# A change to a kernel

A Trainium2 kernel in Tile for eight cores. Each change is traced through the code before it is run; then its result is given, and at the end why.

## The inputs

From the reference program:

~~~python
D_MODEL = 1024
BATCH = 1
SEQ = 1024
DEPTH = 2
GRID_W = 64
CTX_LEN = 256
HEAD_DIM = 64
ROPE_THETA = 10000.0
EPS = 1e-6
ATTN_SCALE = HEAD_DIM ** -0.5
Q_BLOCK = 128
ATT_WIDTH = D_MODEL // 2
ATT_HEADS = ATT_WIDTH // HEAD_DIM
ATT_KV_HEADS = ATT_HEADS // 4
ATT_GROUP = ATT_HEADS // ATT_KV_HEADS
ATT_KV_WIDTH = ATT_KV_HEADS * HEAD_DIM
POOL_WINDOWS = (2, 4, 8, 16)
POOL_WIDTH = D_MODEL // 4
POOL_GROUP_DIM = POOL_WIDTH // len(POOL_WINDOWS)
NA_WIDTH = D_MODEL // 4
NA_HEADS = NA_WIDTH // HEAD_DIM
NA_KH_MAX = 8
NA_KW = 16
MIX_WIDTH = ATT_WIDTH + POOL_WIDTH + NA_WIDTH
IN_SPLITS = (ATT_WIDTH, ATT_KV_WIDTH, ATT_KV_WIDTH, ATT_WIDTH,
             POOL_WIDTH, POOL_WIDTH,
             NA_WIDTH, NA_WIDTH, NA_WIDTH, NA_WIDTH)
IN_OFFSETS = tuple(int(o) for o in np.cumsum((0,) + IN_SPLITS))
IN_WIDTH = IN_OFFSETS[-1]
SPLIT_POINTS = IN_OFFSETS[1:-1]
kernel_name = "hybrid_parallel_heads_diffusion_block"
_drawn_inputs = setup_float32
def setup_float32(seed: int = 0) -> dict:
    key = jax.random.key(0)
    ks = jax.random.split(key, 16)
    f32 = jnp.float32
    n = lambda k, shape: jax.random.normal(k, shape, f32)
    return {
        "x": n(ks[0], (BATCH, SEQ, D_MODEL)),
        "c": n(ks[1], (BATCH, D_MODEL)),
        "ctx": n(ks[2], (BATCH, CTX_LEN, D_MODEL)),
        "c_ctx": n(ks[3], (D_MODEL,)),
        "norm_gain": 1.0 + 0.02 * n(ks[4], (DEPTH, D_MODEL)),
        "w_mod": 0.5 * D_MODEL ** -0.5 * n(ks[5], (DEPTH, D_MODEL, 3 * D_MODEL)),
        "b_mod": 0.02 * n(ks[6], (DEPTH, 3 * D_MODEL)),
        "w_in": D_MODEL ** -0.5 * n(ks[7], (DEPTH, D_MODEL, IN_WIDTH)),
        "att_q_gain": 1.0 + 0.02 * n(ks[8], (DEPTH, HEAD_DIM)),
        "att_k_gain": 1.0 + 0.02 * n(ks[9], (DEPTH, HEAD_DIM)),
        "pool_w": POOL_GROUP_DIM ** -0.5 * n(ks[10], (DEPTH, len(POOL_WINDOWS), POOL_GROUP_DIM, POOL_GROUP_DIM)),
        "pool_scale": 1.0 + 0.02 * n(ks[11], (DEPTH, POOL_WIDTH)),
        "na_q_gain": 1.0 + 0.02 * n(ks[12], (DEPTH, HEAD_DIM)),
        "na_k_gain": 1.0 + 0.02 * n(ks[13], (DEPTH, HEAD_DIM)),
        "na_rpb": 0.1 * n(ks[14], (DEPTH, NA_HEADS, 2 * NA_KH_MAX - 1, 2 * NA_KW - 1)),
        "w_out": MIX_WIDTH ** -0.5 * n(ks[15], (DEPTH, MIX_WIDTH, D_MODEL)),
    }
def setup_float32(seed=0):
    import zlib
    import numpy as np
    out = dict(_drawn_inputs(seed))
    spreads = {}
    factors = {'ctx': 5.203,
     'norm_gain': 8.0,
     'b_mod': 4.77,
     'att_q_gain': 8.0,
     'att_k_gain': 8.0,
     'pool_scale': 8.0,
     'na_q_gain': 8.0,
     'na_k_gain': 8.0,
     'na_rpb': 28.187}
    for name, (base, spread) in spreads.items():
        noise = np.random.default_rng([zlib.crc32(name.encode()), seed]).standard_normal(out[name].shape)
        drawn = base * np.exp(spread * noise) if base else spread * noise
        out[name] = __import__('jax').numpy.asarray(drawn.astype(out[name].dtype))
    for name, factor in factors.items():
        out[name] = (out[name] * factor).astype(out[name].dtype)
    return out
def setup_inputs():
    return {k: jnp.asarray(v).astype(jnp.bfloat16) for k, v in setup_float32(0).items()}
~~~

## The kernel

This version passes the check below. Parts that the changes do not touch are left out, as marked.

~~~python
from contextlib import ExitStack
import numpy as np
import concourse.bass as bass
import concourse.tile as tile
from concourse import mybir
F32 = mybir.dt.float32
F16 = mybir.dt.float16
BF = mybir.dt.bfloat16
ACT = mybir.ActivationFunctionType
ALU = mybir.AluOpType
AX = mybir.AxisListType
GROUPS = [list(range(8))]
EPS = 1e-6
NEG = -30000.0
MARGIN = 640
RPB = 4 * 15 * 31
def input_shard_spec():
    c = ("core_a", "core_b", "hbm")
    return {
        "x": (None, c, None),
        "ctx": (None, c, None),
        "w_mod": (None, None, c),
        "b_mod": (None, c),
    }
def const_table():
    t = np.zeros((128, 512), np.float16)
    t[:, 0:128] = np.eye(128)
    for b in range(2):
        t[64 * b:64 * b + 64, 128 + 64 * b:192 + 64 * b] = 1.0
    for m in range(128):
        if m % 32 < 16:
            t[m + 16, 256 + m] = -1.0
        else:
            t[m - 16, 256 + m] = 1.0
    t[:, 384:512] = 1.0
    return t
def core_table():
    t = np.zeros((8, 128, 1280), np.float32)
    d = np.arange(128)
    inv = 10000.0 ** (-((d % 16).astype(np.float64)) / 16.0)
    for c in range(8):
        tok = 128 * c + np.arange(128)
        row, col = tok // 64, tok % 64
        pos = np.where(((d % 64) < 32)[:, None], row[None, :], col[None, :])
        ang = pos * inv[:, None]
        t[c, :, 0:128] = np.cos(ang)
        t[c, :, 128:160] = 1.0
        t[c, :, 160:288] = np.sin(ang)
        for j in range(2):
            for half in range(2):
                w = (2, 4, 8, 16)[2 * j + half]
                ps = slice(64 * half, 64 * half + 64)
                for n, base, seq, off in ((128, 128 * c, 1024, 0), (32, 32 * c, 256, 128)):
                    g = base + np.arange(n)
                    lo = np.maximum(g - w // 2, 0)
                    hi = np.minimum(g + w // 2 - 1, seq - 1)
                    t[c, ps, 320 + 160 * j + off:320 + 160 * j + off + n] = 1.0 / (hi - lo + 1)
        s = min(max(c - 2, 0), 3)
        r = 2 * c + np.arange(128) // 64
        qc = np.arange(128) % 64
        r0 = np.clip(r - 4, 0, 8)
        c0 = np.clip(qc - 8, 0, 48)
        kr = 2 * s + np.arange(640) // 64
        kc = np.arange(640) % 64
        ok = ((kr[None, :] >= r0[:, None]) & (kr[None, :] < r0[:, None] + 8)
              & (kc[None, :] >= c0[:, None]) & (kc[None, :] < c0[:, None] + 16))
        t[c, :, 640:1280] = np.where(ok, 0.0, NEG)
    return t.astype(np.float16)
def kernel(tc, ins, outs):
    nc = tc.nc
    with ExitStack() as es:
        Kernel(tc, nc, ins, outs, es).run()
class Kernel:
    def __init__(self, tc, nc, ins, outs, es):
        self.tc, self.nc, self.ins, self.outs = tc, nc, ins, outs
        self.p = es.enter_context(tc.sbuf_pool(name="per", bufs=1))
        self.w = es.enter_context(tc.sbuf_pool(name="wts", bufs=1))
        self.t = es.enter_context(tc.sbuf_pool(name="tmp", bufs=2))
        self.ps = es.enter_context(tc.psum_pool(name="ps", bufs=1))
    def sm(self, shape, dt=F32):
        return self.ps.tile(shape, dt, name="sm", tag="sm", bufs=3)
    def st(self, shape=(128, 2, 512), dt=F32):
        return self.ps.tile(list(shape), dt, name="st", tag="st", bufs=2)
    def ot(self, shape):
        return self.ps.tile(shape, F32, name="ot", tag="ot", bufs=1)
    def mm(self, out, l, r, start=True, stop=True, skip=False):
        return self.nc.tensor.matmul(out, lhsT=l, rhs=r, start=start, stop=stop, skip_group_check=skip)
    def load_weights(self, l):
        nc, w = self.nc, self.w
        wi = self.ins["w_in"][l].rearrange("(j p) n -> p j n", p=128)
        wo = self.ins["w_out"][l]
        def ld(name, a, b):
            t = w.tile([128, 8, b - a], BF, name=name, tag=name)
            nc.sync.dma_start(out=t[:], in_=wi[:, :, a:b])
            return t
        W = {}
        W["kva"] = ld("kva", 512, 768)
        W["kvn"] = ld("kvn", 2048, 2560)
        W["zbn"] = ld("zbn", 1280, 2048)
        W["aq"] = ld("aq", 0, 512)
        W["ag"] = ld("ag", 768, 1280)
        W["ng"] = ld("ng", 2560, 2816)
        o = w.tile([128, 8, 1024], BF, name="wo", tag="wo")
        nc.sync.dma_start(out=o[0:64, 0:4, :], in_=wo[0:256, :].rearrange("(i p) n -> p i n", p=64))
        nc.sync.dma_start(out=o[64:128, 0:4, :], in_=wo[256:512, :].rearrange("(i p) n -> p i n", p=64))
        nc.sync.dma_start(out=o[:, 4:8, :], in_=wo[512:1024, :].rearrange("(j p) n -> p j n", p=128))
        W["o"] = o
        return W
    def run(self):
        nc, tc, ins, p = self.nc, self.tc, self.ins, self.p
        nc.scalar.preload_act_table_set("natural_log_exp_and_others")
        CC = p.tile([128, 2, 8], BF, name="CC")
        nc.sync.dma_start(out=CC[:, 0, :], in_=ins["c"][0].rearrange("(p j) -> p j", j=8))
        nc.scalar.dma_start(out=CC[:, 1, :], in_=ins["c_ctx"].rearrange("(p j) -> p j", j=8))
        WM = []
        wm = p.tile([128, 8, 512], BF, name="wm0", tag="wm0")
        nc.sync.dma_start(out=wm[:, :, 0:384], in_=ins["w_mod"][0].rearrange("(p j) n -> p j n", j=8))
        WM.append(wm)
        XN = p.tile([128, 1024], BF, name="XN", tag="XN")
        CN = p.tile([32, 1024], BF, name="CN", tag="CN")
        SR = p.tile([34, 128], BF, name="SR")
        nc.scalar.dma_start(out=SR[16:22, :], in_=ins["b_mod"].rearrange("l (j p) -> (l j) p", p=128))
        CT = p.tile([128, 512], F16, name="CT")
        nc.scalar.dma_start(out=CT[:], in_=nc.inline_tensor(const_table(), name="constt")[:, :])
        nc.scalar.dma_start(out=XN[:], in_=ins["x"][0])
        nc.scalar.dma_start(out=CN[:], in_=ins["ctx"][0])
        nc.gpsimd.dma_start(out=SR[0:16, :], in_=ins["norm_gain"].rearrange("l (j p) -> (l j) p", p=128))
        nc.gpsimd.dma_start(out=SR[22:26, :], in_=ins["pool_scale"].rearrange("l (j p) -> (l j) p", p=128))
        for i, n in enumerate(("att_q_gain", "att_k_gain", "na_q_gain", "na_k_gain")):
            nc.gpsimd.dma_start(out=SR[26 + 2 * i:28 + 2 * i, :].rearrange("l (t d) -> l t d", t=2),
                                in_=ins[n][:, :].unsqueeze(1).to_broadcast([2, 2, 64]))
        self.I16, self.BO, self.ROT, self.ONE = CT[:, 0:128], CT[:, 128:256], CT[:, 256:384], CT[:, 384:512]
        pid = nc.partition_id()
        self.pid = pid
        self.s = (pid >= 3) + (pid >= 4) + (pid >= 5)
        ctab = nc.inline_tensor(core_table(), name="coret")
        TB = p.tile([128, 1280], F16, name="TB")
        nc.gpsimd.dma_start(out=TB[:], in_=ctab[bass.ds(pid, 1)].rearrange("o p f -> (o p) f"))
        self.COS, self.SIN, self.INV, self.MASK = TB[:, 0:160], TB[:, 160:320], TB[:, 320:640], TB[:, 640:1280]
        W = self.load_weights(0)
        wm = p.tile([128, 8, 384], BF, name="wm1")
        nc.sync.dma_start(out=wm[:], in_=ins["w_mod"][1].rearrange("(p j) n -> p j n", j=8))
        WM.append(wm)
        self.setup_bufs()
        SC0 = p.tile([128, 2, 8], F32, name="SC0")
        SC = p.tile([128, 8, 2], F16, name="SC")
        nc.scalar.activation(SC0[:], CC[:], ACT.Exp, scale=-1.0)
        nc.vector.tensor_scalar_add(SC0[:], SC0[:], 1.0)
        nc.vector.reciprocal(SC0[:], SC0[:])
        nc.vector.tensor_mul(SC[:].rearrange("p j v -> p v j"), CC[:], SC0[:])
        IB = p.tile([128, 128], BF, name="IB")
        nc.vector.tensor_copy(IB[:], self.I16)
        self.IB = IB
        SM = p.tile([128, 34], F32, name="SM")
        pt = self.sm([128, 34], BF)
        nc.tensor.transpose(pt[:], SR[:], IB[0:34, 0:34])
        nc.vector.tensor_copy(SM[:], pt[:])
        nc.vector.tensor_scalar_mul(SM[:, 26:28], SM[:, 26:28], 0.125)
        nc.vector.tensor_scalar_mul(SM[:, 30:32], SM[:, 30:32], 0.125)
        self.SM = SM
        MG = [self.mod(0, WM[0], SC)]
        XT = p.tile([128, 8, 160], F32, name="XT")
        self.XT = XT
        self.SSQ = self.ot([128, 160])
        for g in range(2):
            q = self.st([128, 4, 256], BF)
            for jj in range(4):
                j = 4 * g + jj
# ... lines 169 to 171 left out
            sq = self.t.tile([128, 4, 160], BF, name="sqs", bufs=2)
            nc.scalar.activation(sq[:], q[:, :, 0:160], ACT.Square)
            for jj in range(4):
                self.mm(self.SSQ[:], self.ONE, sq[:, jj, :], g == 0 and jj == 0, g == 1 and jj == 3)
        self.setup_bias()
        MG.append(None)
        for l in range(2):
            if l == 1:
                W = self.load_weights(1)
            self.layer(l, W, MG, WM, SC)
        self.final()
    def mod(self, l, wm, SC):
        nc, tc, p = self.nc, self.tc, self.p
        q = self.sm([128, 3, 2])
        for cc in range(3):
            for j in range(8):
                self.mm(q[:, cc, :], wm[:, j, cc * 128:cc * 128 + 128], SC[:, j, :], j == 0, j == 7)
        MP = p.tile([128, 6], F32, name=f"MP{l}")
        nc.vector.tensor_add(MP[:].rearrange("p (c v) -> p c v", v=2), q[:],
                             self.SM[:, 16 + 3 * l:19 + 3 * l].unsqueeze(2).to_broadcast([128, 3, 2]))
        MG = p.tile([128, 8, 6], F32, name=f"MG{l}")
        with tc.collective(replica_groups=GROUPS, shared_outs=[MG[:]], sems=1, stream=f"m{l}") as cc:
            inc = cc.remote_dma_broadcast_einops(MG[:], MP[:], remote_sem=cc.sems[0], repeat="R p f -> S p R f")
            cc.wait_inc(cc.sems[0], inc, acquire=[MG[:]])
        return MG
    def rstd(self, out, q, n, shape):
        nc = self.nc
        ln = self.t.tile(shape, F32, name="ln" + str(shape[1]))
        nc.scalar.activation(ln[:], q, ACT.Ln, scale=1.0 / n, bias=self.epsb[:, 0:1])
        nc.scalar.activation(out, ln[:], ACT.Exp, scale=-0.5)
    def setup_bufs(self):
        nc, p = self.nc, self.p
        self.epsb = p.tile([128, 1], F32, name="epsb")
        nc.vector.memset(self.epsb[:], EPS)
        self.KA = [p.tile([128, 8, 160], F16, name=f"KA{i}") for i in range(2)]
        self.QA = [p.tile([128, 4, 128], F16, name=f"QA{i}") for i in range(2)]
        self.QC = [p.tile([128, 4, 32], F16, name=f"QC{i}") for i in range(2)]
        self.KC = [p.tile([128, 256], F16, name=f"KC{i}") for i in range(2)]
        self.KN = [p.tile([128, 2, 896], F16, name=f"KN{i}") for i in range(2)]
        self.QZ = [p.tile([128, 2, 160], F16, name=f"QZ{i}") for i in range(2)]
        self.QM = [p.tile([128, 2, 160], F16, name=f"QM{i}") for i in range(2)]
        for k in range(2):
            o = slice(64, 128) if k == 0 else slice(0, 64)
            r = slice(64, 65) if k == 0 else slice(0, 1)
            for T, one in ((self.KA, 1), (self.KC, 1), (self.KN, 1), (self.QA, 0), (self.QC, 0), (self.QZ, 0), (self.QM, 0)):
                nc.vector.memset(T[k][o], 0.0)
                if one:
                    nc.vector.memset(T[k][r], 1.0)
        self.KP = p.tile([128, 3, 160], F16, name="KP")
        self.VP = p.tile([128, 6, 65], F16, name="VP")
        self.VPc = p.tile([32, 6, 65], F16, name="VPc")
        nc.vector.memset(self.VP[:], 1.0)
        nc.vector.memset(self.VPc[:], 1.0)
        self.KG = p.tile([128, 8, 2, 160], F16, name="KG")
        self.VG = p.tile([128, 8, 6, 65], F16, name="VG")
        self.VN = p.tile([128, 5, 4, 65], F16, name="VN")
        self.VC = p.tile([128, 2, 6, 65], F16, name="VC")
        self.Z = p.tile([128, 2, 192], F32, name="Z")
        self.ZE = p.tile([128, 2, 32], F16, name="ZE")
        self.ZG = p.tile([128, 10, 64], F16, name="ZG")
        nc.vector.memset(self.ZG[:, 0, :], 0.0)
        nc.vector.memset(self.ZG[:, 9, :], 0.0)
        self.Vd = [nc.dram_tensor(f"vctx{l}", [256, 390], F16) for l in range(2)]
        PW = p.tile([128, 2, 2, 128], BF, name="PW")
        nc.vector.memset(PW[:], 0.0)
        pw = self.ins["pool_w"].rearrange("l (j t) i o -> t i (l j) o", t=2)
        for h in range(2):
            nc.sync.dma_start(out=PW[64 * h:64 * h + 64, :, :, 64 * h:64 * h + 64].rearrange("p l j o -> p (l j) o"), in_=pw[h])
        self.PW = PW
    def setup_bias(self):
        nc, p = self.nc, self.p
        wd = 2 * MARGIN + 2 * RPB
        scr = nc.dram_tensor("rpbs", [64, wd], BF)
        z = p.tile([64, MARGIN], BF, name="zrow")
        nc.vector.memset(z[:], 0.0)
        nc.sync.dma_start(out=scr[:, 0:MARGIN], in_=z[:])
        nc.sync.dma_start(out=scr[:, MARGIN + 2 * RPB:wd], in_=z[:])
        nc.sync.dma_start(out=scr[:, MARGIN:MARGIN + 2 * RPB],
                          in_=self.ins["na_rpb"].rearrange("l h a b -> (l h a b)").unsqueeze(0).to_broadcast([64, 2 * RPB]))
        e = (self.s - self.pid) * 62
        self.RAW = []
        for l in range(2):
            raw = p.tile([128, 4, 15, 64], BF, name=f"braw{l}")
            for rr in range(2):
                src = bass.AP(tensor=scr, offset=e + (MARGIN + l * RPB + (7 - rr) * 31 + 15),
                              ap=[[wd - 1, 64], [31, 55], [1, 64]])
                nc.sync.dma_start(out=raw[64 * rr:64 * rr + 64].rearrange("p h a b -> p (h a) b")[:, 0:55, :], in_=src)
            self.RAW.append(raw)
    def bias(self, l):
        nc = self.nc
        B = self.p.tile([128, 4, 640], F16, name="BIAS", tag="BIAS")
        for h in range(4):
            nc.gpsimd.tensor_add(B[:, h, :], self.RAW[l][:, h, 0:10, :].rearrange("p a b -> p (a b)"), self.MASK)
        return B
    def layer(self, l, W, MG, WM, SC):
        nc, tc, p, t = self.nc, self.tc, self.p, self.t
        SM, XT = self.SM, self.XT
        ctxq = l == 0
        TW = 160 if ctxq else 128
        mg = MG[l][:].rearrange("p r (c v) -> p (r c) v", v=2)
        rs = t.tile([128, 160], F32, name="rsx", bufs=1)
        self.rstd(rs[:], self.SSQ[:], 1024, [128, 160])
        Aa = t.tile([128, 8, 2], F32, name="Aa", bufs=1)
        nc.vector.scalar_tensor_tensor(Aa[:], mg[:, 8:16, :], 1.0, SM[:, 8 * l:8 * l + 8].unsqueeze(2).to_broadcast([128, 8, 2]),
                                       op0=ALU.add, op1=ALU.mult)
        H = p.tile([128, 8, 160], F16, name="H")
        for g in range(4):
            hn = t.tile([128, 2, 160], F32, name="hn", bufs=2)
            nc.vector.tensor_mul(hn[:], XT[:, 2 * g:2 * g + 2, :], rs[:].unsqueeze(1).to_broadcast([128, 2, 160]))
            for jj in range(2):
                j = 2 * g + jj
                nc.vector.tensor_scalar(H[:, j, 0:128], hn[:, jj, 0:128], Aa[:, j, 0:1], mg[:, j, 0:1], op0=ALU.mult, op1=ALU.add)
                nc.scalar.activation(H[:, j, 128:160], hn[:, jj, 128:160], ACT.Identity, scale=Aa[:, j, 1:2], bias=mg[:, j, 1:2])
        def proj(out, wt, tw):
            for j in range(8):
                self.mm(out, wt(j), H[:, j, 0:tw], j == 0, j == 7)
        def proj2(out, w, i, tw):
            for j in range(8):
                for k in range(2):
                    c0 = 64 * i + 256 * k
                    self.mm(out[64 * k:64 * k + 64], w[:, j, c0:c0 + 64], H[:, j, 0:tw], j == 0, j == 7)
        def qknorm(raw, q, tag, sh):
            sq = t.tile([128] + sh, BF, name="sq" + tag, bufs=1)
            nc.scalar.activation(sq[:], raw, ACT.Square)
            f = sq[:].rearrange("p b c f -> p (b c) f") if len(sh) == 3 else sq[:]
            qf = [q[:, b, c, :] for b in range(sh[0]) for c in range(sh[1])] if len(sh) == 3 else [q[:, c, :] for c in range(sh[0])]
            for c, o in enumerate(qf):
                self.mm(o, self.BO, f[:, c, :])
            r = t.tile([128] + sh, F32, name="rs" + tag, bufs=1)
            nc.scalar.activation(r[:], q, ACT.Ln, scale=1.0 / 64, bias=self.epsb[:, 0:1])
            nc.scalar.activation(r[:], r[:], ACT.Exp, scale=-0.5)
            return r
        gcol = {n: SM[:, 26 + 2 * i + l:27 + 2 * i + l] for i, n in enumerate(("aq", "ak", "nq", "nk"))}
        lo, hi, full = slice(0, 64), slice(64, 128), slice(0, 128)
        KA, QA, KN, QZ, QM, QC, KC = self.KA, self.QA, self.KN, self.QZ, self.QM, self.QC, self.KC
        souts = [KA[0][lo], KA[1][hi], self.KG[:], self.VG[:], self.ZG[:, 1:9, :]]
        with tc.collective(replica_groups=GROUPS, shared_outs=souts + [self.Vd[l][:, :]], sems=6, stream=f"l{l}") as cc:
# ... lines 309 to 313 left out
            kn = t.tile([128, 160], F16, name="kn", bufs=1)
# ... lines 315 to 317 left out
            k1 = t.tile([128, 160], F16, name="kt1", bufs=1)
            k2 = t.tile([128, 160], F16, name="kt2", bufs=1)
            nc.vector.tensor_mul(k1[:], kn[:], self.COS)
            nc.vector.tensor_mul(k2[:], kr[:], self.SIN)
            nc.vector.tensor_add(self.KP[:, 0, :], k1[:], k2[:])
            i0 = cc.remote_dma_broadcast_einops(KA[0][lo], self.KP[lo, 0, :], remote_sem=sem[0], repeat="R p f -> S p R f")
            i1 = cc.remote_dma_broadcast_einops(KA[1][hi], self.KP[hi, 0, :], remote_sem=sem[1], repeat="R p f -> S p R f")
            kq = self.sm([128, 2, 160])
            for c in range(2):
                proj(kq[:, c, :], lambda j: W["kvn"][:, j, 128 * c:128 * c + 128], 160)
# ... lines 328 to 332 left out
            for j in range(8):
                self.mm(vx[:, 0:128], H[:, j, 0:128], W["kva"][:, j, 128:256], j == 0, j == 7)
            for j in range(8):
                self.mm(vx[:, 128:384], H[:, j, 0:128], W["kvn"][:, j, 256:512], j == 0, j == 7)
            nc.vector.tensor_copy(self.VP[:, :, 0:64], vx[:].rearrange("p (h d) -> p h d", d=64))
            i3 = cc.remote_dma_broadcast_einops(self.VG[:].rearrange("p r h d -> p r (h d)"), self.VP[:].rearrange("p h d -> p (h d)"),
                                                remote_sem=sem[3], repeat="R p f -> S p R f")
            vc = self.sm([32, 384])
            for j in range(8):
                self.mm(vc[:, 0:128], H[:, j, 128:160], W["kva"][:, j, 128:256], j == 0, j == 7)
# ... lines 343 to 350 left out
            Z = self.Z
# ... lines 352 to 358 left out
            i5 = cc.remote_dma_broadcast_einops(self.ZG[:, 1:9, :], self.ZE[:].rearrange("p c f -> p (c f)"), remote_sem=sem[5],
                                                repeat="R p f -> S p R f")
            cc.wait_inc(sem[0], i0, acquire=[KA[0][lo]])
            cc.wait_inc(sem[1], i1, acquire=[KA[1][hi]])
            cc.wait_inc(sem[2], i2, acquire=[self.KG[:]])
            cc.wait_inc(sem[3], i3, acquire=[self.VG[:]])
# ... lines 365 to 374 left out
        qn = t.tile([128, 2, 2, TW], F16, name="qn", bufs=1)
        for b in range(2):
            nc.vector.scalar_tensor_tensor(qn[:, b], v3(qq)[:, b, 0:2], gcol["aq"], r[:, b, 0:2], op0=ALU.mult, op1=ALU.mult)
        for k, rows in ((0, lo), (1, hi)):
# ... lines 379 to 385 left out
        t1 = t.tile([128, 4, TW], F16, name="rt1", bufs=1)
        t2 = t.tile([128, 2, 2, TW], F16, name="rt2", bufs=1)
# ... lines 388 to 390 left out
        t2f = t2[:].rearrange("p a b f -> p (a b) f")
        for k, rows in ((0, lo), (1, hi)):
            nc.vector.tensor_add(QA[k][rows], t1[rows, :, 0:128], t2f[rows, :, 0:128])
            if ctxq:
                nc.gpsimd.tensor_add(QC[k][rows], t1[rows, :, 128:160], t2f[rows, :, 128:160])
        G = t.tile([128, 8, 160], F32, name="G", bufs=1)
        GE = t.tile([128, 8, 160], F32, name="GE", bufs=1)
        SG = t.tile([128, 8, 160], BF, name="SG", bufs=1)
        for g0, g1 in ((0, 3), (3, 6), (6, 8)):
            q = self.sm([128, 3, 160])
            for c in range(g0, g1):
                if c < 4:
# ... lines 403 to 411 left out
        nc.scalar.activation(e, g, ACT.Exp, scale=-1.0)
        nc.scalar.activation(e, e, ACT.Ln, bias=1.0)
        nc.scalar.activation(e, e, ACT.Exp, scale=-1.0)
        nc.gpsimd.tensor_mul(SG[:, :, 0:TW], g, e)
        s = self.s
        for k, rows in ((0, lo), (1, hi)):
            nc.vector.tensor_copy(KC[k][rows, :].rearrange("p (r f) -> p r f", r=8), KA[k][rows, :, 128:160])
        for k, rows in ((0, lo), (1, hi)):
            nc.gpsimd.tensor_copy(KN[k][rows, :, 0:640].rearrange("p c (r f) -> p r c f", r=5),
                                  self.KG[rows, bass.ds(s, 5), :, 0:128])
            nc.gpsimd.tensor_copy(KN[k][rows, :, 640:896].rearrange("p c (r f) -> p r c f", r=8),
                                  self.KG[rows, :, :, 128:160])
        nc.gpsimd.dma_start(out=self.VC[:].rearrange("p c h d -> p c (h d)"), in_=self.Vd[l][:, :].rearrange("(c p) f -> p c f", p=128))
        self.B = self.bias(l)
        nc.gpsimd.tensor_copy(self.VN[:], self.VG[:, bass.ds(s, 5), 2:6, :])
        MIX = t.tile([128, 8, 160], BF, name="MIX", bufs=1)
# ... lines 428 to 431 left out
        self.ON = t.tile([128, 4, 2, 64], F16, name="ON", bufs=1)
# ... lines 433 to 444 left out
        if l == 1:
            self.XO = p.tile([128, 8, 128], BF, name="XO", tag="XN")
        else:
            self.SSQ = self.ot([128, 160])
        for n in range(8):
# ... lines 450 to 453 left out
            if l == 0:
                nc.vector.scalar_tensor_tensor(XT[:, n, 0:128], y[:, 0:128], mg[:, 16 + n, 0:1], XT[:, n, 0:128], op0=ALU.mult, op1=ALU.add)
                nc.vector.scalar_tensor_tensor(XT[:, n, 128:160], y[:, 128:160], mg[:, 16 + n, 1:2], XT[:, n, 128:160], op0=ALU.mult, op1=ALU.add)
                sq = self.t.tile([128, 160], BF, name="sqx", bufs=3)
                nc.scalar.activation(sq[:], XT[:, n, :], ACT.Square)
                self.mm(self.SSQ[:], self.ONE, sq[:], n == 0, n == 7)
            else:
                nc.vector.scalar_tensor_tensor(self.XO[:, n, :], y[:, 0:128], mg[:, 16 + n, 0:1], XT[:, n, 0:128], op0=ALU.mult, op1=ALU.add)
    def att_max(self, k):
        nc, t = self.nc, self.t
        rows = (slice(0, 64), slice(64, 128))[k]
        mrow = (slice(64, 65), slice(0, 1))[k]
        QA, KA, KC = self.QA[k], self.KA[k], self.KC[k]
        MX = t.tile([128, 4, 2], F32, name="MX", bufs=2)
        NM = t.tile([128, 4], F16, name="NM", bufs=2)
        for ip in range(2):
            for i in (2 * ip, 2 * ip + 1):
                S = self.st()
                for half in range(2):
                    self.mm(S[:, half, :], QA[rows, i, :], KA[rows, 4 * half:4 * half + 4, 0:128])
                nc.vector.tensor_reduce(MX[:, i, 0:1], S[:], axis=AX.XY, op=ALU.max)
            q = self.sm([128, 2, 256])
            for ii in range(2):
                self.mm(q[:, ii, :], QA[rows, 2 * ip + ii, :], KC[rows, :])
            nc.vector.tensor_reduce(MX[:, 2 * ip:2 * ip + 2, 1:2], q[:], axis=AX.X, op=ALU.max)
        nc.vector.tensor_reduce(NM[:], MX[:], axis=AX.X, op=ALU.max, negate=True)
        q = self.sm([128, 4, 128])
        for i in range(4):
            self.mm(q[mrow, i, :], NM[:, i:i + 1], self.I16)
        nc.scalar.copy(QA[mrow], q[mrow])
    def att_pv(self, k):
        nc, t = self.nc, self.t
        QA, KA, KC = self.QA[k], self.KA[k], self.KC[k]
        O = self.ot([128, 4, 65])
        for cp in range(5):
            S = self.st()
# ... lines 490 to 493 left out
            PT = t.tile([128, 2, 512], F16, name="PT", bufs=3)
# ... lines 495 to 500 left out
        rc = t.tile([128, 4], F32, name="rc")
        nc.vector.reciprocal(rc[:], O[:, :, 64])
        nc.vector.tensor_mul(self.ON[:, :, k, :], O[:, :, 0:64], rc[:].unsqueeze(2).to_broadcast([128, 4, 64]))
    def pool_branch(self, l, Z, SG, MIX, ctxq):
        nc, t = self.nc, self.t
        pid = self.pid
# ... lines 507 to 512 left out
        S = [t.tile([128, 2, 192], F32, name=f"S{i}", bufs=1) for i in range(4)]
# ... lines 514 to 517 left out
        PL = t.tile([128, 2, 160], F16, name="PL", bufs=1)
        PF = t.tile([128, 2, 160], F32, name="PF", bufs=1)
# ... lines 520 to 534 left out
    def ctx_attention(self, SG, MIX):
        nc, t = self.nc, self.t
        QC, KC, KN, QZ, QM = self.QC, self.KC, self.KN, self.QZ, self.QM
        rows2 = (slice(0, 64), slice(64, 128))
        mrow = (slice(64, 65), slice(0, 1))
        NC = t.tile([128, 3], F16, name="NCm", bufs=1)
# ... lines 541 to 559 left out
        P1 = t.tile([128, 2, 2, 128], F16, name="P1", bufs=1)
# ... lines 561 to 565 left out
        P2 = t.tile([128, 4, 2, 32], F16, name="P2", bufs=1)
        nc.scalar.activation(P2[:], q[:], ACT.Exp)
        OC = t.tile([128, 2, 2, 64], F16, name="OC", bufs=1)
        O = self.sm([128, 2, 65])
# ... lines 570 to 572 left out
        rc = t.tile([128, 3], F32, name="rcc", bufs=1)
        nc.vector.reciprocal(rc[:, 0:2], O[:, :, 64])
        nc.vector.tensor_mul(OC[:, 0], O[:, :, 0:64], rc[:, 0:2].unsqueeze(2).to_broadcast([128, 2, 64]))
        O = self.sm([128, 65])
# ... lines 577 to 589 left out
    def na_max(self):
        nc, t = self.nc, self.t
        KN, QZ, QM, B = self.KN, self.QZ, self.QM, self.B
        mrow = (slice(64, 65), slice(0, 1))
        MX = t.tile([128, 4, 2], F32, name="MXN", bufs=1)
        NM = t.tile([128, 4], F16, name="NMN", bufs=1)
        for h in range(4):
            k, j = h % 2, h // 2
            q = self.sm([128, 512])
            self.mm(q[:], QZ[k][:, j, 0:128], KN[k][:, j, 0:512], True, False)
            self.mm(q[:], self.I16, B[:, h, 0:512], False, True)
            nc.vector.tensor_reduce(MX[:, h, 0:1], q[:], axis=AX.X, op=ALU.max)
            q = self.sm([128, 384])
            self.mm(q[:], QZ[k][:, j, 0:128], KN[k][:, j, 512:896], True, False, skip=True)
            self.mm(q[:, 0:128], self.I16, B[:, h, 512:640], False, True, skip=True)
            nc.vector.tensor_reduce(MX[:, h, 1:2], q[:], axis=AX.X, op=ALU.max)
        nc.vector.tensor_reduce(NM[:], MX[:], axis=AX.X, op=ALU.max, negate=True)
        for k in range(2):
            q = self.sm([128, 2, 128])
# ... lines 609 to 611 left out
    def na_attention(self, SG, MIX):
        nc, t = self.nc, self.t
        KN, QZ, QM, B = self.KN, self.QZ, self.QM, self.B
        O = self.ot([128, 4, 65])
        for h in range(4):
            k, j = h % 2, h // 2
            S = self.st()
            for c in range(7):
                o = S[:, c // 4, 128 * (c % 4):128 * (c % 4) + 128]
                self.mm(o, KN[k][:, j, 128 * c:128 * c + 128], QM[k][:, j, 0:128], True, c >= 5)
                if c < 5:
                    self.mm(o, B[:, h, 128 * c:128 * c + 128], self.I16, False, True)
            PT = t.tile([128, 2, 512], F16, name="PT", bufs=3)
# ... lines 625 to 629 left out
        rc = t.tile([128, 4], F32, name="rcn", bufs=1)
        nc.vector.reciprocal(rc[:], O[:, :, 64])
        ON = t.tile([128, 4, 64], F16, name="ONN", bufs=1)
# ... lines 633 to 637 left out
    def final(self):
        nc, tc, p = self.nc, self.tc, self.p
        YO = p.tile([128, 1024], BF, name="YO", tag="CN")
        OG = [(self.w, self.p)[h].tile([128, 8, 512], BF, name=f"OG{h}", tag=("kvn", "wm0")[h]) for h in range(2)]
        out = self.outs[0][0].rearrange("(r p) f -> p r f", p=128)
        with tc.collective(replica_groups=GROUPS, shared_outs=[OG[0][:], OG[1][:]], sems=2, stream="out") as cc:
            incs = []
            for h in range(2):
                q = self.sm([128, 4, 128], BF)
                for j in range(4):
                    nc.tensor.transpose(q[:, j, :], self.XO[:, 4 * h + j, :], self.IB[:])
                c0 = 512 * h
                nc.scalar.copy(YO[:, c0:c0 + 512], q[:].rearrange("p a b -> p (a b)"))
                incs.append(cc.remote_dma_broadcast_einops(OG[h][:], YO[:, c0:c0 + 512], remote_sem=cc.sems[h],
                                                           repeat="R p f -> S p R f"))
            for h in range(2):
                c0 = 512 * h
                cc.wait_inc(cc.sems[h], incs[h], acquire=[OG[h][:]])
        for h in range(2):
            c0 = 512 * h
            nc.sync.dma_start(out=out[:, :, c0:c0 + 512], in_=OG[h][:])
~~~

## The check

Each version is built for the chip and then run in the instruction-level simulator with its race detector on. The run must end, and the outputs must be finite and agree with the reference within bounds. A version can fail by a data race, a semaphore race, a deadlock, NaN or inf, wrong values, a read of memory that it has not written, or a refusal by the build. The simulator fills memory that was never written with NaN and refuses most reads of bytes that still belong to an earlier tile. Tile gives a tile its slot at its first write; tiles of one tag take their slots in the order in which the code first writes them, while other ready work may be reordered; a deadlock over slots is found when the kernel is built.

## Change 1, to the kernel above

~~~diff
--- before.py
+++ after.py
@@ -12,7 +12,9 @@
 GROUPS = [list(range(8))]
 EPS = 1e-6
 NEG = -30000.0
-MARGIN = 640
+MARGIN = 512
+SHIFT = 434
+RAWN = SHIFT + 186 + 3 * 465 + 9 * 31 + 64
 RPB = 4 * 15 * 31
 def input_shard_spec():
     c = ("core_a", "core_b", "hbm")
@@ -85,27 +87,28 @@
         return self.ps.tile(shape, F32, name="ot", tag="ot", bufs=1)
     def mm(self, out, l, r, start=True, stop=True, skip=False):
         return self.nc.tensor.matmul(out, lhsT=l, rhs=r, start=start, stop=stop, skip_group_check=skip)
-    def load_weights(self, l):
+    def after(self, inst, dep, sync=True):
+        cls = mybir.DependencyClass.Sync if sync else mybir.DependencyClass.NoSync
+        self.tc.add_manual_dep(inst.ins, dep.ins.name, mybir.DependencyInfo(cls, mybir.DependencyReason.DATA), reason="order of loads")
+    def load_w(self, W, l, names, dep=None):
         nc, w = self.nc, self.w
         wi = self.ins["w_in"][l].rearrange("(j p) n -> p j n", p=128)
         wo = self.ins["w_out"][l]
-        def ld(name, a, b):
-            t = w.tile([128, 8, b - a], BF, name=name, tag=name)
-            nc.sync.dma_start(out=t[:], in_=wi[:, :, a:b])
-            return t
-        W = {}
-        W["kva"] = ld("kva", 512, 768)
-        W["kvn"] = ld("kvn", 2048, 2560)
-        W["zbn"] = ld("zbn", 1280, 2048)
-        W["aq"] = ld("aq", 0, 512)
-        W["ag"] = ld("ag", 768, 1280)
-        W["ng"] = ld("ng", 2560, 2816)
-        o = w.tile([128, 8, 1024], BF, name="wo", tag="wo")
-        nc.sync.dma_start(out=o[0:64, 0:4, :], in_=wo[0:256, :].rearrange("(i p) n -> p i n", p=64))
-        nc.sync.dma_start(out=o[64:128, 0:4, :], in_=wo[256:512, :].rearrange("(i p) n -> p i n", p=64))
-        nc.sync.dma_start(out=o[:, 4:8, :], in_=wo[512:1024, :].rearrange("(j p) n -> p j n", p=128))
-        W["o"] = o
-        return W
+        span = {"kva": (512, 768), "kvn": (2048, 2560), "zbn": (1280, 2048), "aq": (0, 512), "ag": (768, 1280), "ng": (2560, 2816)}
+        for name in names:
+            if name == "o":
+                o = w.tile([128, 8, 1024], BF, name="wo", tag="wo")
+                ds = [nc.sync.dma_start(out=o[0:64, 0:4, :], in_=wo[0:256, :].rearrange("(i p) n -> p i n", p=64)),
+                      nc.sync.dma_start(out=o[64:128, 0:4, :], in_=wo[256:512, :].rearrange("(i p) n -> p i n", p=64)),
+                      nc.sync.dma_start(out=o[:, 4:8, :], in_=wo[512:1024, :].rearrange("(j p) n -> p j n", p=128))]
+            else:
+                a, b = span[name]
+                o = w.tile([128, 8, b - a], BF, name=name, tag=name)
+                ds = [nc.sync.dma_start(out=o[:], in_=wi[:, :, a:b])]
+            W[name] = o
+            if dep is not None:
+                for d in ds:
+                    self.after(d, dep)
     def run(self):
         nc, tc, ins, p = self.nc, self.tc, self.ins, self.p
         nc.scalar.preload_act_table_set("natural_log_exp_and_others")
@@ -118,16 +121,17 @@
         WM.append(wm)
         XN = p.tile([128, 1024], BF, name="XN", tag="XN")
         CN = p.tile([32, 1024], BF, name="CN", tag="CN")
-        SR = p.tile([34, 128], BF, name="SR")
-        nc.scalar.dma_start(out=SR[16:22, :], in_=ins["b_mod"].rearrange("l (j p) -> (l j) p", p=128))
+        SRa = p.tile([22, 128], BF, name="SRa")
+        SRb = p.tile([12, 128], BF, name="SRb")
+        nc.scalar.dma_start(out=SRa[16:22, :], in_=ins["b_mod"].rearrange("l (j p) -> (l j) p", p=128))
         CT = p.tile([128, 512], F16, name="CT")
         nc.scalar.dma_start(out=CT[:], in_=nc.inline_tensor(const_table(), name="constt")[:, :])
         nc.scalar.dma_start(out=XN[:], in_=ins["x"][0])
         nc.scalar.dma_start(out=CN[:], in_=ins["ctx"][0])
-        nc.gpsimd.dma_start(out=SR[0:16, :], in_=ins["norm_gain"].rearrange("l (j p) -> (l j) p", p=128))
-        nc.gpsimd.dma_start(out=SR[22:26, :], in_=ins["pool_scale"].rearrange("l (j p) -> (l j) p", p=128))
+        nc.gpsimd.dma_start(out=SRa[0:16, :], in_=ins["norm_gain"].rearrange("l (j p) -> (l j) p", p=128))
+        nc.gpsimd.dma_start(out=SRb[0:4, :], in_=ins["pool_scale"].rearrange("l (j p) -> (l j) p", p=128))
         for i, n in enumerate(("att_q_gain", "att_k_gain", "na_q_gain", "na_k_gain")):
-            nc.gpsimd.dma_start(out=SR[26 + 2 * i:28 + 2 * i, :].rearrange("l (t d) -> l t d", t=2),
+            nc.gpsimd.dma_start(out=SRb[4 + 2 * i:6 + 2 * i, :].rearrange("l (t d) -> l t d", t=2),
                                 in_=ins[n][:, :].unsqueeze(1).to_broadcast([2, 2, 64]))
         self.I16, self.BO, self.ROT, self.ONE = CT[:, 0:128], CT[:, 128:256], CT[:, 256:384], CT[:, 384:512]
         pid = nc.partition_id()
@@ -137,11 +141,10 @@
         TB = p.tile([128, 1280], F16, name="TB")
         nc.gpsimd.dma_start(out=TB[:], in_=ctab[bass.ds(pid, 1)].rearrange("o p f -> (o p) f"))
         self.COS, self.SIN, self.INV, self.MASK = TB[:, 0:160], TB[:, 160:320], TB[:, 320:640], TB[:, 640:1280]
-        W = self.load_weights(0)
-        wm = p.tile([128, 8, 384], BF, name="wm1")
-        nc.sync.dma_start(out=wm[:], in_=ins["w_mod"][1].rearrange("(p j) n -> p j n", j=8))
-        WM.append(wm)
-        self.setup_bufs()
+        W = {}
+        self.load_w(W, 0, ["kva"])
+        self.epsb = p.tile([128, 1], F32, name="epsb")
+        nc.vector.memset(self.epsb[:], EPS)
         SC0 = p.tile([128, 2, 8], F32, name="SC0")
         SC = p.tile([128, 8, 2], F16, name="SC")
         nc.scalar.activation(SC0[:], CC[:], ACT.Exp, scale=-1.0)
@@ -152,13 +155,12 @@
         nc.vector.tensor_copy(IB[:], self.I16)
         self.IB = IB
         SM = p.tile([128, 34], F32, name="SM")
-        pt = self.sm([128, 34], BF)
-        nc.tensor.transpose(pt[:], SR[:], IB[0:34, 0:34])
-        nc.vector.tensor_copy(SM[:], pt[:])
-        nc.vector.tensor_scalar_mul(SM[:, 26:28], SM[:, 26:28], 0.125)
-        nc.vector.tensor_scalar_mul(SM[:, 30:32], SM[:, 30:32], 0.125)
+        pt = self.sm([128, 22], BF)
+        nc.tensor.transpose(pt[:], SRa[:], IB[0:22, 0:22])
+        nc.vector.tensor_copy(SM[:, 0:22], pt[:])
         self.SM = SM
         MG = [self.mod(0, WM[0], SC)]
+        self.load_w(W, 0, ["kvn", "zbn", "aq"], self.mp)
         XT = p.tile([128, 8, 160], F32, name="XT")
         self.XT = XT
         self.SSQ = self.ot([128, 160])
@@ -173,12 +175,16 @@
             nc.scalar.activation(sq[:], q[:, :, 0:160], ACT.Square)
             for jj in range(4):
                 self.mm(self.SSQ[:], self.ONE, sq[:, jj, :], g == 0 and jj == 0, g == 1 and jj == 3)
-        self.setup_bias()
+        pt = self.sm([128, 12], BF)
+        nc.tensor.transpose(pt[:], SRb[:], IB[0:12, 0:12])
+        nc.vector.tensor_copy(SM[:, 22:34], pt[:])
+        nc.vector.tensor_scalar_mul(SM[:, 26:28], SM[:, 26:28], 0.125)
+        nc.vector.tensor_scalar_mul(SM[:, 30:32], SM[:, 30:32], 0.125)
+        self.setup_bufs()
         MG.append(None)
+        self.W1 = {}
         for l in range(2):
-            if l == 1:
-                W = self.load_weights(1)
-            self.layer(l, W, MG, WM, SC)
+            self.layer(l, W if l == 0 else self.W1, MG, WM, SC)
         self.final()
     def mod(self, l, wm, SC):
         nc, tc, p = self.nc, self.tc, self.p
@@ -187,7 +193,7 @@
             for j in range(8):
                 self.mm(q[:, cc, :], wm[:, j, cc * 128:cc * 128 + 128], SC[:, j, :], j == 0, j == 7)
         MP = p.tile([128, 6], F32, name=f"MP{l}")
-        nc.vector.tensor_add(MP[:].rearrange("p (c v) -> p c v", v=2), q[:],
+        self.mp = nc.vector.tensor_add(MP[:].rearrange("p (c v) -> p c v", v=2), q[:],
                              self.SM[:, 16 + 3 * l:19 + 3 * l].unsqueeze(2).to_broadcast([128, 3, 2]))
         MG = p.tile([128, 8, 6], F32, name=f"MG{l}")
         with tc.collective(replica_groups=GROUPS, shared_outs=[MG[:]], sems=1, stream=f"m{l}") as cc:
@@ -201,8 +207,6 @@
         nc.scalar.activation(out, ln[:], ACT.Exp, scale=-0.5)
     def setup_bufs(self):
         nc, p = self.nc, self.p
-        self.epsb = p.tile([128, 1], F32, name="epsb")
-        nc.vector.memset(self.epsb[:], EPS)
         self.KA = [p.tile([128, 8, 160], F16, name=f"KA{i}") for i in range(2)]
         self.QA = [p.tile([128, 4, 128], F16, name=f"QA{i}") for i in range(2)]
         self.QC = [p.tile([128, 4, 32], F16, name=f"QC{i}") for i in range(2)]
@@ -212,16 +216,15 @@
         self.QM = [p.tile([128, 2, 160], F16, name=f"QM{i}") for i in range(2)]
         for k in range(2):
             o = slice(64, 128) if k == 0 else slice(0, 64)
-            r = slice(64, 65) if k == 0 else slice(0, 1)
-            for T, one in ((self.KA, 1), (self.KC, 1), (self.KN, 1), (self.QA, 0), (self.QC, 0), (self.QZ, 0), (self.QM, 0)):
+            for T in (self.KA, self.KC, self.KN):
+                nc.gpsimd.memset(T[k][o], 1.0)
+            for T in (self.QA, self.QC, self.QZ, self.QM):
                 nc.vector.memset(T[k][o], 0.0)
-                if one:
-                    nc.vector.memset(T[k][r], 1.0)
         self.KP = p.tile([128, 3, 160], F16, name="KP")
         self.VP = p.tile([128, 6, 65], F16, name="VP")
         self.VPc = p.tile([32, 6, 65], F16, name="VPc")
-        nc.vector.memset(self.VP[:], 1.0)
-        nc.vector.memset(self.VPc[:], 1.0)
+        nc.vector.memset(self.VP[:, :, 64:65], 1.0)
+        nc.vector.memset(self.VPc[:, :, 64:65], 1.0)
         self.KG = p.tile([128, 8, 2, 160], F16, name="KG")
         self.VG = p.tile([128, 8, 6, 65], F16, name="VG")
         self.VN = p.tile([128, 5, 4, 65], F16, name="VN")
@@ -236,32 +239,33 @@
         nc.vector.memset(PW[:], 0.0)
         pw = self.ins["pool_w"].rearrange("l (j t) i o -> t i (l j) o", t=2)
         for h in range(2):
-            nc.sync.dma_start(out=PW[64 * h:64 * h + 64, :, :, 64 * h:64 * h + 64].rearrange("p l j o -> p (l j) o"), in_=pw[h])
+            nc.gpsimd.dma_start(out=PW[64 * h:64 * h + 64, :, :, 64 * h:64 * h + 64].rearrange("p l j o -> p (l j) o"), in_=pw[h])
         self.PW = PW
-    def setup_bias(self):
+        wd = 2 * MARGIN + 2 * RPB
+        self.scr = nc.dram_tensor("rpbs", [1, wd], BF)
+        z = p.tile([1, MARGIN], BF, name="zrow")
+        nc.vector.memset(z[:], 0.0)
+        nc.gpsimd.dma_start(out=self.scr[:, 0:MARGIN], in_=z[:])
+        nc.gpsimd.dma_start(out=self.scr[:, MARGIN + 2 * RPB:wd], in_=z[:])
+        nc.gpsimd.dma_start(out=self.scr[:, MARGIN:MARGIN + 2 * RPB],
+                            in_=self.ins["na_rpb"].rearrange("l h a b -> (l h a b)").unsqueeze(0))
+    def load_bias(self, dep):
         nc, p = self.nc, self.p
-        wd = 2 * MARGIN + 2 * RPB
-        scr = nc.dram_tensor("rpbs", [64, wd], BF)
-        z = p.tile([64, MARGIN], BF, name="zrow")
-        nc.vector.memset(z[:], 0.0)
-        nc.sync.dma_start(out=scr[:, 0:MARGIN], in_=z[:])
-        nc.sync.dma_start(out=scr[:, MARGIN + 2 * RPB:wd], in_=z[:])
-        nc.sync.dma_start(out=scr[:, MARGIN:MARGIN + 2 * RPB],
-                          in_=self.ins["na_rpb"].rearrange("l h a b -> (l h a b)").unsqueeze(0).to_broadcast([64, 2 * RPB]))
-        e = (self.s - self.pid) * 62
         self.RAW = []
         for l in range(2):
-            raw = p.tile([128, 4, 15, 64], BF, name=f"braw{l}")
-            for rr in range(2):
-                src = bass.AP(tensor=scr, offset=e + (MARGIN + l * RPB + (7 - rr) * 31 + 15),
-                              ap=[[wd - 1, 64], [31, 55], [1, 64]])
-                nc.sync.dma_start(out=raw[64 * rr:64 * rr + 64].rearrange("p h a b -> p (h a) b")[:, 0:55, :], in_=src)
+            raw = p.tile([128, RAWN], BF, name=f"braw{l}")
+            src = bass.AP(tensor=self.scr, offset=MARGIN + l * RPB + 7 * 31 + 15 - SHIFT, ap=[[-31, 2], [-1, 64], [1, RAWN]])
+            self.after(nc.sync.dma_start(out=raw[:], in_=src), dep)
             self.RAW.append(raw)
     def bias(self, l):
         nc = self.nc
         B = self.p.tile([128, 4, 640], F16, name="BIAS", tag="BIAS")
+        e = (self.s - self.pid) * 62 + SHIFT
+        r = self.RAW[l]
         for h in range(4):
-            nc.gpsimd.tensor_add(B[:, h, :], self.RAW[l][:, h, 0:10, :].rearrange("p a b -> p (a b)"), self.MASK)
+            win = r[:, bass.ds(e + h * 465, 9 * 31 + 64)]
+            src = bass.AP(tensor=win.tensor, offset=win.offset, ap=[win.ap[0], [31, 10], [1, 64]])
+            nc.gpsimd.tensor_add(B[:, h, :].rearrange("p (a b) -> p a b", b=64), src, self.MASK.rearrange("p (a b) -> p a b", b=64))
         return B
     def layer(self, l, W, MG, WM, SC):
         nc, tc, p, t = self.nc, self.tc, self.p, self.t
@@ -275,13 +279,15 @@
         nc.vector.scalar_tensor_tensor(Aa[:], mg[:, 8:16, :], 1.0, SM[:, 8 * l:8 * l + 8].unsqueeze(2).to_broadcast([128, 8, 2]),
                                        op0=ALU.add, op1=ALU.mult)
         H = p.tile([128, 8, 160], F16, name="H")
+        hn = t.tile([128, 8, 160], F32, name="G", tag="G", bufs=1)
         for g in range(4):
-            hn = t.tile([128, 2, 160], F32, name="hn", bufs=2)
-            nc.vector.tensor_mul(hn[:], XT[:, 2 * g:2 * g + 2, :], rs[:].unsqueeze(1).to_broadcast([128, 2, 160]))
-            for jj in range(2):
-                j = 2 * g + jj
-                nc.vector.tensor_scalar(H[:, j, 0:128], hn[:, jj, 0:128], Aa[:, j, 0:1], mg[:, j, 0:1], op0=ALU.mult, op1=ALU.add)
-                nc.scalar.activation(H[:, j, 128:160], hn[:, jj, 128:160], ACT.Identity, scale=Aa[:, j, 1:2], bias=mg[:, j, 1:2])
+            nc.vector.tensor_mul(hn[:, 2 * g:2 * g + 2, :], XT[:, 2 * g:2 * g + 2, :], rs[:].unsqueeze(1).to_broadcast([128, 2, 160]))
+        for j in range(8):
+            if j in (3, 6):
+                nc.scalar.activation(H[:, j, 0:128], hn[:, j, 0:128], ACT.Identity, scale=Aa[:, j, 0:1], bias=mg[:, j, 0:1])
+            else:
+                nc.vector.tensor_scalar(H[:, j, 0:128], hn[:, j, 0:128], Aa[:, j, 0:1], mg[:, j, 0:1], op0=ALU.mult, op1=ALU.add)
+            nc.scalar.activation(H[:, j, 128:160], hn[:, j, 128:160], ACT.Identity, scale=Aa[:, j, 1:2], bias=mg[:, j, 1:2])
         def proj(out, wt, tw):
             for j in range(8):
                 self.mm(out, wt(j), H[:, j, 0:tw], j == 0, j == 7)
@@ -319,7 +325,9 @@
             k2 = t.tile([128, 160], F16, name="kt2", bufs=1)
             nc.vector.tensor_mul(k1[:], kn[:], self.COS)
             nc.vector.tensor_mul(k2[:], kr[:], self.SIN)
-            nc.vector.tensor_add(self.KP[:, 0, :], k1[:], k2[:])
+            kadd = nc.vector.tensor_add(self.KP[:, 0, :], k1[:], k2[:])
+            if l == 0:
+                self.load_w(W, 0, ["ag", "ng"], kadd)
             i0 = cc.remote_dma_broadcast_einops(KA[0][lo], self.KP[lo, 0, :], remote_sem=sem[0], repeat="R p f -> S p R f")
             i1 = cc.remote_dma_broadcast_einops(KA[1][hi], self.KP[hi, 0, :], remote_sem=sem[1], repeat="R p f -> S p R f")
             kq = self.sm([128, 2, 160])
@@ -334,7 +342,13 @@
                 self.mm(vx[:, 0:128], H[:, j, 0:128], W["kva"][:, j, 128:256], j == 0, j == 7)
             for j in range(8):
                 self.mm(vx[:, 128:384], H[:, j, 0:128], W["kvn"][:, j, 256:512], j == 0, j == 7)
-            nc.vector.tensor_copy(self.VP[:, :, 0:64], vx[:].rearrange("p (h d) -> p h d", d=64))
+            vadd = nc.vector.tensor_copy(self.VP[:, :, 0:64], vx[:].rearrange("p (h d) -> p h d", d=64))
+            if l == 0:
+                self.load_bias(vadd)
+                self.load_w(W, 0, ["o"], vadd)
+                wm = p.tile([128, 8, 384], BF, name="wm1")
+                self.after(nc.sync.dma_start(out=wm[:], in_=self.ins["w_mod"][1].rearrange("(p j) n -> p j n", j=8)), vadd)
+                WM.append(wm)
             i3 = cc.remote_dma_broadcast_einops(self.VG[:].rearrange("p r h d -> p r (h d)"), self.VP[:].rearrange("p h d -> p (h d)"),
                                                 remote_sem=sem[3], repeat="R p f -> S p R f")
             vc = self.sm([32, 384])
@@ -393,7 +407,7 @@
             nc.vector.tensor_add(QA[k][rows], t1[rows, :, 0:128], t2f[rows, :, 0:128])
             if ctxq:
                 nc.gpsimd.tensor_add(QC[k][rows], t1[rows, :, 128:160], t2f[rows, :, 128:160])
-        G = t.tile([128, 8, 160], F32, name="G", bufs=1)
+        G = t.tile([128, 8, 160], F32, name="G", tag="G", bufs=1)
         GE = t.tile([128, 8, 160], F32, name="GE", bufs=1)
         SG = t.tile([128, 8, 160], BF, name="SG", bufs=1)
         for g0, g1 in ((0, 3), (3, 6), (6, 8)):
@@ -415,7 +429,9 @@
         nc.gpsimd.tensor_mul(SG[:, :, 0:TW], g, e)
         s = self.s
         for k, rows in ((0, lo), (1, hi)):
-            nc.vector.tensor_copy(KC[k][rows, :].rearrange("p (r f) -> p r f", r=8), KA[k][rows, :, 128:160])
+            kcc = nc.vector.tensor_copy(KC[k][rows, :].rearrange("p (r f) -> p r f", r=8), KA[k][rows, :, 128:160])
+        if l == 0:
+            self.load_w(self.W1, 1, ["kva", "kvn", "zbn", "aq", "ag", "ng"], kcc)
         for k, rows in ((0, lo), (1, hi)):
             nc.gpsimd.tensor_copy(KN[k][rows, :, 0:640].rearrange("p c (r f) -> p r c f", r=5),
                                   self.KG[rows, bass.ds(s, 5), :, 0:128])
@@ -459,6 +475,8 @@
                 self.mm(self.SSQ[:], self.ONE, sq[:], n == 0, n == 7)
             else:
                 nc.vector.scalar_tensor_tensor(self.XO[:, n, :], y[:, 0:128], mg[:, 16 + n, 0:1], XT[:, n, 0:128], op0=ALU.mult, op1=ALU.add)
+        if l == 0:
+            self.load_w(self.W1, 1, ["o"])
     def att_max(self, k):
         nc, t = self.nc, self.t
         rows = (slice(0, 64), slice(64, 128))[k]
~~~

### Trace

1. Hunks in order.
   - Constants: `MARGIN` becomes 512, and `SHIFT` and `RAWN` are new.
   - `load_weights` becomes `after` plus `load_w`, on the same pool `w` and the same tags.
   - `SR` splits into `SRa` [22,128] and `SRb` [12,128], with two transposes into `SM`.
   - The layer 0 loads are spread out, gated on `self.mp`, `kadd` and `vadd`. `wm1` moves into layer 0.
   - `epsb` moves earlier and `setup_bufs` moves later. K memsets go to gpsimd with 1.0, and `VP`/`VPc` memsets shrink to column 64.
   - `PW` loads move to the gpsimd queue. `scr` shrinks to one row.
   - `braw` becomes [128, RAWN]. `bias` reads it at a register offset.
   - `hn` becomes [128,8,160] under tag "G". Two `H` blocks move to ScalarE.
   - Layer 1 weights load inside layer 0 into `self.W1`, all but "o" gated on `kcc`.

2. Constants and DRAM bounds. RPB = 4·15·31 = 1860 and wd = 1024 + 3720 = 4744. RAWN = 434 + 186 + 1395 + 279 + 64 = 2358. The load starts at `MARGIN + l * RPB + 7 * 31 + 15 - SHIFT`, which is 310 for l=0 and 2170 for l=1. The pattern `[[-31, 2], [-1, 64], [1, RAWN]]` reaches down to 310-31-63 = 216 and up to 2170+2357 = 4527, inside 0..4743. The three writes of `self.scr` cover 0..511, 512..4231 and 4232..4743, so every byte read has a writer.

3. Are those writes ordered before the read, now that writers sit on the gpsimd queue and readers on sync? Both sides name the tensor `scr`, so Tile sees a read after a write. The question is whether negative steps make the footprint miss a writer. Even a crude footprint from start to last element gives 310..2573 for l=0, meeting the left and middle writes. For l=1 it gives 2170..4433, meeting the middle and right writes. The writers that matter overlap either way, and the Trainium skill's DMA page requires a completion semaphore here, which Tile emits for such an overlap.

4. Is the bias value the same? The old element at partition 64rr+qc, row 15h+a, column b was row qc of `scr` at e0 + MARGIN + l·RPB + (7-rr)·31 + 15 - qc + 465h + 31a + b, with e0 = (s-pid)·62. The new raw[p,f] is `scr` at MARGIN + l·RPB + 217 + 15 - 434 - 31rr - qc + f. It is read at f = e0 + 434 + 465h + 31a + b, and the 434 cancels. Core 0, h=0: e=434, window 434..776. Core 3 (s=1): e=310. Core 7 (s=3): e=186, and h=3 starts at 1581. The largest end is 434+1395+343 = 2172. Treating s and pid as independent gives e from 0 to 620, and 620+1395+343 = 2358, exactly RAWN. A range check on the registers also fits.

5. Is the bias operand legal? `ap=[win.ap[0], [31, 10], [1, 64]]` keeps dim 0 as the partition step, and the later dims stay inside 343 elements of the row. bf16 at any element offset is aligned. Output and `MASK` are both viewed as [128,10,64]. All three operands are SBUF, so GpSimd may touch them. The `RAW` tile is filled whole by one DMA before `self.bias(l)`.

6. The `braw` DMA has a source shaped [2,64,2358] and a destination [128,2358]. Element counts agree at 301824, and row-major order maps (rr,qc) to 64rr+qc. Destination partitions come from dim 0. The Trainium skill does not say that both sides must have equal rank, or that a DRAM step may not be negative. This stays a residual build risk; nothing printed turns it into a fault.

7. `SRa` and `SRb`. `norm_gain` fills 0..15 and `b_mod` 16..21, so `SRa` is complete. `pool_scale` fills 0..3 and the gains 4..11, so `SRb` is complete. Transposes write 22 and 12 columns, both even, so the two-slot write of bf16 transposes (the Trainium skill's PSUM page) stays in place. `SM[:, 22:34]` puts pool_scale at 22 and the gains at 26+2i, matching `gcol`. `mod(0)` reads only 16..18 of the already written 0..21. The 0.125 scaling still follows its columns' write.

8. K memsets to ones: does the idle half now leak into scores? `QA`, `QC`, `QZ` and `QM` keep `memset(T[k][o], 0.0)` over the same half, and K holds finite 1.0 there. So the extra products are 0·1, and row `mrow` still meets 1.0. In `na_max`, `QZ[k][:, j, 0:128]` against `KN[k]` adds 64 zeros. `att_max` contracts only `rows`. Bodies of `att_pv` and `ctx_attention` are partly left out; their Q operands keep zero in the idle half outside row `mrow`. The question closes on the retained Q memset.

9. `VP`: `vadd` writes `[:, :, 0:64]` from 384 columns = 6·64, and the memset writes column 64, so all 65 are written before the broadcast of `VP`. The copy into `VPc` lies in lines left out; the memset still supplies its column 64.

10. Slots of the layer 1 weights. `load_w(self.W1, 1, [...], kcc)` asks for the single slots of kva, kvn, zbn, aq, ag and ng. A layer 0 use traced after that point would deadlock if it had to wait for one of these loads. Printed uses of kva and kvn lie in the collective. The gate loop over `range(g0, g1)` ends before `kcc`. Lines hiding zbn and aq uses are left out, but q and gate tiles `qn`, `QA`, `G` and `SG` are produced before `kcc`. "o" is requested after the `n` loop. Layer 0 keeps its own dict `W`, so no name is overwritten.

11. Can the sync queue block itself? Its order is c, wm0, kva, then kvn/zbn/aq behind `mp`, ag/ng behind `kadd`, bias, o and wm1 behind `vadd`, and W1, all but its "o", behind `kcc`. `mp` needs wm0 and SRa; `kadd` needs kva; `vadd` needs kva and kvn. `kcc`, the copy for k=1, needs arrivals of i1, sent right after `kadd` on each core. Each gate depends only on earlier loads, so no cycle appears. The direction of `add_manual_dep` fits "from inst depends on the named one". `WM[1]` exists once `vadd` is traced; the call of `mod(1, ...)` is left out.

12. Tag "G", bufs=1: the order is hn, G, hn, G. All reads of hn build `H`, which the gate projections need before G's first write. G ends at `tensor_mul(SG...)`, before the next layer's hn. No cycle. hn is written over 160 columns in four groups of two, covering j 0..7. For j=3 and 6 ScalarE computes Identity with scale `Aa[:, j, 0:1]` and bias `mg[:, j, 0:1]`, the same affine map in fp32.

13. Space shrinks: each braw goes from 7680 to 4716 bytes, the old hn of 2560 bytes vanishes, and zrow drops by 256. `PW` on gpsimd has no cast and still follows its memset by overlap.

14. Weighing: no traced place gives a fault. The riskiest new access is the register-offset window of `braw`, closed by RAWN = 620+1395+343 and the cancelling SHIFT. What remains is the builder's view of the [2,64,N] negative-step DMA, the manual dependencies and the unseen zbn uses. The forecast is that the version passes.

Verdict before the run: it passes the check (chance of passing: 77 in 100).

### Result

The version was refused by the build.

~~~text
ValueError: I-389: neuron-cc cannot compile the DMA traced at kernel.py:283. Its source access pattern on rpbs is [[-31, 2], [-1, 64], [1, 2358]] ([step, count] in elements, after Bass reshaped it to match the other side), starting at element 310. Dim 0 has a step of -31, and only a later dim may step backwards through DRAM. Issue one DMA for each step of dim 0, or copy in forward order and reorder afterwards (a matmul with a flipped identity reverses the partitions of finite values).
~~~

## Trying a fix

The build refuses the DMA in `load_bias`. Its source `[[-31, 2], [-1, 64], [1, RAWN]]` on the one-row `rpbs` starts at 512 + 217 + 15 - 434 = 310 for l=0, with RAWN = 2358. Dim 0 is the -31 between the two row parities, and DRAM may be stepped backwards only in a later dim. Step 6 named this as a risk but left it open. Splitting by `rr` alone would leave [-1, 64] as dim 0, the same slip. The line that set this off shrank `rpbs` from 64 rows to one, because the former row pitch made the shift positive: wd - 1 = 4743. The repair restores 64 identical rows and issues one DMA per `rr`, each covering 64 consecutive destination partitions. The static wide load and the register window in `bias` stay. No other printed access steps backwards.

~~~diff
--- before.py
+++ after.py
@@ -243,18 +243,20 @@
         self.PW = PW
         wd = 2 * MARGIN + 2 * RPB
-        self.scr = nc.dram_tensor("rpbs", [1, wd], BF)
-        z = p.tile([1, MARGIN], BF, name="zrow")
+        self.scr = nc.dram_tensor("rpbs", [64, wd], BF)
+        z = p.tile([64, MARGIN], BF, name="zrow")
         nc.vector.memset(z[:], 0.0)
         nc.gpsimd.dma_start(out=self.scr[:, 0:MARGIN], in_=z[:])
         nc.gpsimd.dma_start(out=self.scr[:, MARGIN + 2 * RPB:wd], in_=z[:])
         nc.gpsimd.dma_start(out=self.scr[:, MARGIN:MARGIN + 2 * RPB],
-                            in_=self.ins["na_rpb"].rearrange("l h a b -> (l h a b)").unsqueeze(0))
+                            in_=self.ins["na_rpb"].rearrange("l h a b -> (l h a b)").unsqueeze(0).to_broadcast([64, 2 * RPB]))
     def load_bias(self, dep):
         nc, p = self.nc, self.p
+        wd = 2 * MARGIN + 2 * RPB
         self.RAW = []
         for l in range(2):
             raw = p.tile([128, RAWN], BF, name=f"braw{l}")
-            src = bass.AP(tensor=self.scr, offset=MARGIN + l * RPB + 7 * 31 + 15 - SHIFT, ap=[[-31, 2], [-1, 64], [1, RAWN]])
-            self.after(nc.sync.dma_start(out=raw[:], in_=src), dep)
+            for rr in range(2):
+                src = bass.AP(tensor=self.scr, offset=MARGIN + l * RPB + (7 - rr) * 31 + 15 - SHIFT, ap=[[wd - 1, 64], [1, RAWN]])
+                self.after(nc.sync.dma_start(out=raw[64 * rr:64 * rr + 64, :], in_=src), dep)
             self.RAW.append(raw)
     def bias(self, l):
~~~

Both source steps are now positive, and both sides are 64 by 2358. Within a row the reads span columns 216 to 4527 of 4744, so every element has a writer, and partition 64rr+q gets the same values as before. `zrow` still takes 1024 bytes per partition. The remaining risk is a later refusal or race that this one hid, chiefly the register window in `bias`, the manual dependencies or the layer 1 slots. That leaves passing more likely than not. Chance of passing: 76 in 100.

The patched version passed the check.

The run confirms that the build accepts forward row steps, one DMA per `rr`, and that the check passes; the patched version was not run on a chip. The patch cures the fault, but gives up the one-row `rpbs` and the single load per layer. In the cause, only the number in "the former row pitch made the shift positive: wd - 1 = 4743" is wrong: with `MARGIN` 640 the former value was 4999, and 4743 is the patched one. No run tested the rest of the change alone.

## Why change 1 failed

The rule that decides the case comes from the build's message: in a DMA source on DRAM the outermost dim may not step backwards, though a later dim may. Before the change, the 64 copies of the table protected these lines. A step of one row less one element goes forward in memory and still moves one column back in the table.

On a chip. The build refuses this version, so no program exists and nothing reaches a chip.

The trace in hindsight. Step 6 went wrong. It reached the right DMA, then set the sign of the DRAM step aside because "nothing printed turns it into a fault". The lack of a known prohibition was treated as permission, and the outermost step was not distinguished from the inner one.

The printed evidence was the contrast with the removed source. That version kept 64 copies and the stride `wd - 1` where one copy with a step of -1 would have been simpler. The diff replaces a forward outer step by -31, the only backward outer DMA step in the printed code. That should have weighed more than a forecast of 77 in 100 allowed, although it is the message that gives the exact rule.

Step 2's bounds 216 to 4527 and step 4's cancelling of 434 recount correctly, but they test values and not whether the pattern compiles. Step 14 inherited the error by ranking the register-offset window of `braw` as the riskiest access. The patched version keeps that window and passes.

To carry over. When a change replaces a forward, replicated DRAM layout by a hand-built DMA source with negative steps, check the sign of dim 0 separately from the later dims: the build refuses a backward step in dim 0 even where bounds and values are right.
